# A change to a kernel

A Trainium2 kernel in raw Bass. Each change is traced through the code before it is run; then its result is given, and at the end why.

## The inputs

From the reference program:

~~~python
D_MODEL = 1024
BATCH = 1
SEQ = 256
DEPTH = 2
HEAD_DIM = 64
HEADS_A = 8
HEADS_B = 8
HEADS_C = 8
WIDTH = HEADS_A * HEAD_DIM
N_BRANCH = 3
ROPE_DIM = HEAD_DIM // 4
ROPE_THETA = 500000.0
MOBA_BLOCK = 256
MOBA_TOPK = 3
MOBA_Q_CHUNK = 32
IDX_HEADS = 8
IDX_DIM = 64
DSA_TOPK_MAX = 256
Q_BLOCK = 128
RMS_EPS = 1e-6
SECTION_SIZES = (
    WIDTH, WIDTH, WIDTH, WIDTH,
    WIDTH, WIDTH, WIDTH, WIDTH,
    WIDTH, WIDTH, WIDTH, WIDTH,
    IDX_HEADS * IDX_DIM, IDX_DIM, IDX_HEADS,
    HEADS_C,
    N_BRANCH * D_MODEL,
)
D_IN = sum(SECTION_SIZES)
SPLIT_POINTS = tuple(int(v) for v in np.cumsum(SECTION_SIZES)[:-1])
CTX_LEN = 256
GRID_W = 64
D_FF = 2816
N_MOD = 9
EPS = 1e-6
ROPE_BASE = 10000.0
MLA_HEADS = 8
MLA_NOPE = 64
MLA_ROPE = 32
MLA_V = 64
MLA_Q_LORA = 384
MLA_KV_LORA = 256
CONV_CH = 512
CONV_WIDTH = 31
GQA_HEADS = 8
GQA_KV_HEADS = 2
NA_HEADS = 8
WIN_H = 8
WIN_W = 16
EVEN_KV_COLS = MLA_KV_LORA + MLA_ROPE
EVEN_CONV_OFF = EVEN_KV_COLS + MLA_Q_LORA
def setup_inputs(seed=0):
    out = dict(first_inputs(seed))
    for name, value in second_inputs(seed + 1).items():
        if name != "x":
            out[name + "_2"] = value
    return out
def setup_inputs(seed=0):
    import zlib
    import numpy as np
    out = dict(_drawn_inputs(seed))
    spreads = {}
    factors = {'norm_gain': 3.953,
     'l0_mod_b_2': 3.499,
     'l0_ffn1_norm_2': 8.0,
     'l0_mix_norm_2': 8.0,
     'l0_mla_q_norm_2': 8.0,
     'l0_mla_w_uq_2': 3.094,
     'l0_mla_kv_norm_2': 8.0,
     'l0_mla_q_gain_2': 8.0,
     'l0_mla_k_gain_2': 8.0,
     'l0_conv_glu_b_2': 28.393,
     'l0_conv_dw_b_2': 27.893,
     'l0_conv_ln_g_2': 36.499,
     'l0_conv_ln_b_2': 41.616,
     'l0_ffn2_norm_2': 8.0,
     'l1_mod_b_2': 4.111,
     'l1_ffn1_norm_2': 8.0,
     'l1_mix_norm_2': 8.0,
     'l1_gqa_q_gain_2': 8.0,
     'l1_gqa_k_gain_2': 21.458,
     'l1_na_q_gain_2': 8.0,
     'l1_na_k_gain_2': 23.554,
     'l1_na_rpb_2': 64.0,
     'l1_ffn2_norm_2': 32.73}
    for name, (base, spread) in spreads.items():
        noise = np.random.default_rng([zlib.crc32(name.encode()), seed]).standard_normal(out[name].shape)
        drawn = base * np.exp(spread * noise) if base else spread * noise
        out[name] = __import__('jax').numpy.asarray(drawn.astype(out[name].dtype))
    for name, factor in factors.items():
        out[name] = (out[name] * factor).astype(out[name].dtype)
    return out
~~~

## The kernel

This version passes the check below. Parts that the changes do not touch are left out, as marked.

~~~python
from contextlib import ExitStack, contextmanager
import numpy as np
import concourse.bass as bass
from concourse import mybir
from concourse.alu_op_type import AluOpType as ALU
ACT = mybir.ActivationFunctionType
F32 = mybir.dt.float32
F32R = mybir.dt.float32r
AX_X = mybir.AxisListType.X
P = 128
D = 1024
KD = D // P
SEQ = 256
CTX = 256
TOK = SEQ + CTX
# ... lines 16 to 18 left out
WIDTH = HEADS * HD
KW = WIDTH // P
D_FF = 2816
KF = D_FF // P
KH = KF // 2
# ... lines 24 to 33 left out
SLOTS = 4
SLOT = KD * 256
BANKS = 8
ROTATING = 6
BANK = 512
PARTS = 4
# ... lines 40 to 55 left out
def fillers(nm):
# ... lines 57 to 60 left out
    if nm.startswith("b1"):
        l = int(nm[3])
        for j in range(12):
            out[j + 1].append(("merge", l, j))
    elif nm == "b2.0.att":
        for at, kind in ((1, "mean"), (2, "center"), (3, "square"), (4, "var"), (12, "root"), (13, "scale"), (14, "silu")):
            out[at].append((kind, 0, 0))
# ... lines 68 to 74 stand in the diff
            out[at].append(("split", 1, c))
    return out
def weight_plan():
    plan = []
# ... lines 79 to 92 left out
        for br in range(2):
# ... lines 94 to 96 left out
        for part in "qkvg":
# ... lines 98 to 100 left out
    for l in range(2):
# ... lines 102 to 116 left out
        fill(f"b2.{l}.att")
        plan += [(f"b2.{l}.out", 4, KD * 256)]
        if l == 0:
            mods("b2.0.n2")
        ffn(f"b2.{l}.ffn2")
# ... lines 122 to 128 stand in the diff
    for name, n in items:
        out[name] = (at, n)
        at += n
    return out, at
# ... lines 133 to 151 left out
    def __init__(self, before=None):
        self.before = before
# ... lines 154 to 160 left out
    def step(self, sem, label=None):
        n = self.count[sem.name] = self.count.get(sem.name, 0) + 1
        self.last = (sem.name, n, self.loop_name)
        for name in (label, self.next_label):
            if name is not None:
                assert name not in self.book.labels, name
                self.book.labels[name] = self.last
        self.next_label = None
        if self.loop_name is None:
            return n
        return self.turn * self.stride(self.loop_name, sem.name) + n
    def name_last(self, label):
        self.book.labels[label] = self.last
    def name_next(self, label):
        self.next_label = label
    def stride(self, loop, sem):
        return self.book.before.strides[loop, sem] if self.book.before else 1
    def at(self, label, shift=0, it=None):
        sem, n, loop = self.book.before.labels[label]
        if loop is None:
            return self.sems[sem], n
        stride = self.stride(loop, sem)
        if it is None and loop == self.loop_name:
            return self.sems[sem], self.turn * stride + (n + shift * stride)
        return self.sems[sem], n + (self.book.before.turns[loop] - 1 if it is None else it) * stride
    def new(self, label, shift=0, it=None):
        if self.book.before is None:
            return False
        sem, n, loop = self.book.before.labels[label]
        if self.loop_name is not None:
            return loop == self.loop_name or self.seen.get(sem, 0) < n
        value = self.at(label, shift, it)[1]
        if self.seen.get(sem, 0) >= value:
            return False
        self.seen[sem] = value
        return True
    @contextmanager
    def loop(self, engine, name, turns, first=0):
        before = dict(self.count)
# ... lines 200 to 210 left out
def program(nc, book, weights, d_const, d_param, d_x, d_ctx, d_bias, d_out):
    plan = weight_plan()
    stage_of, start = [], {}
# ... lines 214 to 217 left out
    chunks_of, piece_of, n_pieces = {}, {}, 0
# ... lines 219 to 223 left out
    with ExitStack() as ctx:
        def sb(name, shape):
            return ctx.enter_context(nc.sbuf_tensor(name, shape, F32))
        SLAB = 31880
        slab_at = (nc.sbuf_base + 63) // 64 * 64
# ... lines 229 to 235 left out
        h_hi, h_lo = (ffn_part(f"h_{n}", KD, TOK) for n in ("hi", "lo"))
        hidden_hi, hidden_lo = (ffn_part(f"hidden_{n}", KH, TOK) for n in ("hi", "lo"))
        w_hi, w_lo = (ffn_part(f"w_{n}", PARTS, KH * P) for n in ("hi", "lo"))
        ring_at = (nc.sbuf_base + 31) // 32 * 32
        wring = sb("wring", [P, SLOTS, SLOT])
        ring_lo = nc.alloc_sbuf_tensor_at("ring_lo", [P, SLOTS, SLOT], F32R, offset=ring_at)
# ... lines 242 to 253 left out
        AREAS = ((2 * KD * TOK, 2 * KD * TOK + 2 * KH * TOK), (2 * KD * TOK + 2 * KH * TOK + PARTS * KH * P, SLAB))
# ... lines 255 to 260 left out
        landed = [ctx.enter_context(nc.semaphore(f"weights_landed{i}")) for i in range(SLOTS)]
# ... lines 262 to 273 left out
        class Space:
            def __init__(self):
                self.at = [a for a, _ in AREAS]
            def take(self, *shape, area=0):
                n = int(np.prod(shape))
                v = slab[:, self.at[area]:self.at[area] + n]
                self.at[area] += n
                assert self.at[area] <= AREAS[area][1], (area, self.at)
                if len(shape) == 2:
                    v = v.rearrange("p (a b) -> p a b", a=shape[0])
                if len(shape) == 3:
                    v = v.rearrange("p (a b c) -> p a b c", a=shape[0], b=shape[1])
                return v
        def flat(v):
            return v.rearrange("p a b -> p (a b)")
        s1 = Space()
        qT = [s1.take(KW, SEQ) for _ in range(3)]
# ... lines 291 to 297 stand in the diff
        qiT = slab[:, probs_at:probs_at + KW * SEQ].rearrange("p (a b) -> p a b", a=KW)
        work = slab[:, probs_at + KW * SEQ:probs_at + KW * SEQ + 2 * BANK].rearrange("p (a b) -> p a b", a=2)
        more_gates = s1.take(4, SEQ, area=1)
# ... lines 301 to 306 stand in the diff
        fz = s1.take(4, 16, area=1)
        csT = s1.take(SEQ, area=1)
        cq = s1.take(QT, 8, area=1)
        top8 = s1.take(8, area=1)
# ... lines 311 to 347 left out
        def slot_of(c):
            return wring[:, c % SLOTS, :]
# ... lines 350 to 358 left out
        def units_of(kind):
            out = []
            if kind in ("moba", "dsa", "fox"):
                br = ("moba", "dsa", "fox").index(kind)
                for pair in range(4):
                    lanes = []
                    for half in range(2):
                        rows, hh = slice(HD * half, HD * half + HD), 2 * pair + half
                        lanes.append(dict(head=hh, rows=rows, mms=[
                            [(qT[br][rows, pair, 0:P], kT[br][rows, pair, 0:P])],
                            [(qT[br][rows, pair, P:SEQ], kT[br][rows, pair, :])]],
                            v=[vv[br][:, t, HD * hh:HD * hh + HD] for t in range(2)]))
# ... lines 371 to 377 stand in the diff
                return [(m_qn[rows, hh // 2, q], m_kn[rows, hh // 2, keys]),
                        (m_qr[a:a + 32, hh // 4, q], m_kr[a:a + 32, keys])]
            if kind == "mla_lat":
                for pair in range(4):
                    for q in range(QT):
                        out.append(dict(
# ... lines 384 to 388 left out
                            first=q == 0, last=q == 1, dst=(h_hi[:, pair, 0:SEQ], h_lo[:, pair, 0:SEQ]), gate=None))
            if kind == "mla_ctx":
                for pair in range(4):
                    out.append(dict(
# ... lines 393 to 398 left out
                        first=True, last=True, dst=(h_hi[:, pair, SEQ:TOK], h_lo[:, pair, SEQ:TOK]), gate=None))
            if kind in ("gqa", "na"):
                for j in range(4):
                    o = j + 4 * (kind == "na")
                    for q in range(QT):
# ... lines 404 to 411 left out
                        out.append(dict(
                            kind=kind, pair=j, q=q, lanes=lanes, blocks=[(0, TOK)], width=TOK,
                            av=[(i, slice(P * i, P * i + P), slice(P * q, P * q + P)) for i in range(4)],
                            first=q == 0, last=q == 1, dst=(h_hi[:, o, 0:SEQ], h_lo[:, o, 0:SEQ]), gate=None))
# ... lines 416 to 469 left out
        def piece_number(nm, half, i=0):
            return piece_of[start[f"{nm}_in0"][0]] + half * PIECES + i
        def tile_number(nm, half, t=0):
# ... lines 473 to 477 left out
        def raw_piece(c, i):
            if i < 2 * KH:
                return slot_of(c)[:, 0:KD * 256].rearrange("p (k n) -> p k n", n=256)[:, :, P * (i % 2):P * (i % 2) + P]
            return slot_of(c)[:, 0:KH * P].rearrange("p (k n) -> p k n", n=P)
        def part_piece(parts, q, i):
            n = KD if i < 2 * KH else KH
            return parts[:, q % PARTS, 0:n * P].rearrange("p (k n) -> p k n", n=P)
        def mixer_hi(q):
# ... lines 486 to 491 stand in the diff
            if nm in ("b1.0", "b1.1"):
# ... lines 493 to 499 stand in the diff
            E = Engine(book, sems)
            sp.dma_start(prm[:, :], d_param).then_inc(s_first, 16)
            sp.dma_start(cst[:, 0:EARLY], d_const[:, 0:EARLY]).then_inc(s_first, 16)
            for i in range(2):
                sp.dma_start(x[:, KH_X * i:KH_X * i + KH_X, 0:SEQ], d_x[:, KH_X * i:KH_X * i + KH_X, :]).then_inc(s_x, 16)
            for c, s in enumerate(stage_of):
                first = max(a for a in start[s] if a <= c)
# ... lines 507 to 512 left out
                if k >= lead + SLOTS:
                    if k > lead + SLOTS:
                        continue
                    with E.loop(sp, s, turns, first=1) as it:
                        for u in range(SLOTS):
                            if E.new(f"w{first + lead + u}", shift=-1):
                                sp.wait_ge(*E.at(f"w{first + lead + u}", shift=-1))
                            sp.dma_start(slot_of(first + lead + u)[:, 0:w],
                                         weights[s][bass.ds(it * SLOTS + (lead + u), 1), :, :].rearrange("a p w -> (a p) w"))\
                              .then_inc(landed[(first + lead + u) % SLOTS], 16)
# ... lines 523 to 527 left out
                sp.dma_start(slot_of(c)[:, 0:w], weights[s][base, :, :]).then_inc(landed[c % SLOTS], 16)
# ... lines 529 to 532 left out
                if s == "b2.1.in" and k == 4:
                    if E.new("b2.1.ffn1_out.x7"):
                        sp.wait_ge(*E.at("b2.1.ffn1_out.x7"))
                    for r in range(4):
                        for hh in range(HEADS):
                            q, part = divmod(r, 2)
# ... lines 539 to 546 left out
        def _(pe):
            E = Engine(book, sems)
            state = dict(c=0, bank=0, o=0, rotating=BANKS)
            occupant = {}
            def take(label, rotating=None, fixed=None):
                rotating = rotating or state["rotating"]
                b = state["bank"] % rotating if fixed is None else fixed
                if fixed is None:
                    state["bank"] = (b + 1) % rotating
                if b in occupant:
                    if E.new(occupant[b] + "'"):
                        pe.wait_ge(*E.at(occupant[b] + "'"))
                occupant[b] = label
                book.banks[label] = b
                return psum[:, b, :]
# ... lines 562 to 568 left out
            def features(nm, c, w, cols, rhs, N, tiles, first=0, rotating=None):
                per = BANK // N
                wv = w[:, 0:len(rhs) * cols].rearrange("p (k n) -> p k n", n=cols)
                for t in range(tiles):
                    if t % per == 0:
                        label = f"{nm}.{first + t // per}"
                        acc = take(label, rotating)
                    for k, (r, lab) in enumerate(rhs):
                        if t == 0 and lab:
                            if E.new(lab):
                                pe.wait_ge(*E.at(lab))
                        mm = product(acc[:, N * (t % per):N * (t % per) + N], wv[:, k, P * t:P * t + P], r, k, len(rhs))
                    if t % per == per - 1 or t == tiles - 1:
                        if t == tiles - 1 and c is not None:
                            E.name_next(f"w{c}")
                        mm.then_inc(projected, 1)
                        E.step(projected, label)
            def features3(nm, c, rhs, N, tiles, first=0, rotating=None, close=True):
                per = BANK // N
                lo = mixer_lo(c)
                for t in range(tiles):
                    q = piece_of[c] + t
                    if t % per == 0:
                        label = f"{nm}.{first + t // per}"
                        acc = take(label, rotating)
                    out = acc[:, N * (t % per):N * (t % per) + N]
                    pe.wait_ge(weights_split, q + 1)
                    for k, (r_hi, r_lo, ready) in enumerate(rhs):
                        if t == 0 and ready:
                            if E.new(ready):
                                pe.wait_ge(*E.at(ready))
                        nc.tensor.matmul(out, mixer_hi(q)[:, k, :], r_hi, start=(k == 0), stop=False)
                        nc.tensor.matmul(out, mixer_hi(q)[:, k, :], r_lo, start=False, stop=False)
                        mm = nc.tensor.matmul(out, lo[:, k, P * t:P * t + P], r_hi, start=False, stop=(k == len(rhs) - 1))
                    if t == tiles - 1 and close:
                        E.name_next(f"w{c}")
                    mm.then_inc(piece_multiplied, 1)
                    E.step(piece_multiplied, label if t % per == per - 1 or t == tiles - 1 else None)
            def tokens3(nm, c, lhs, halves, toks, first=0, close=True):
# ... lines 608 to 610 left out
                lo = mixer_lo(c)
                pe.wait_ge(weights_split, piece_of[c] + halves[-1] + 1)
                for i, t in enumerate(toks):
# ... lines 614 to 618 left out
                    last = close and i == len(toks) - 1
                    for k, (l_hi, l_lo, ready) in enumerate(lhs):
                        if ready:
                            if E.new(ready):
                                pe.wait_ge(*E.at(ready))
                        hi = w_hi[:, q % PARTS:q % PARTS + len(halves), P * k:P * k + P]
                        nc.tensor.matmul(out2, l_hi[:, P * t:P * t + P], hi, start=(k == 0), stop=False)
                        mm = nc.tensor.matmul(out2, l_lo[:, P * t:P * t + P], hi, start=False, stop=False)
                        if last and k == len(lhs) - 1 and len(halves) == 2:
                            mm.then_inc(piece_multiplied, 1)
# ... lines 629 to 631 left out
                    if last:
                        E.name_next(f"w{c}")
                        mm.then_inc(piece_multiplied, 1)
                        E.step(piece_multiplied, label)
# ... lines 636 to 641 stand in the diff
                wv = w[:, 0:len(lhs) * cols].rearrange("p (k n) -> p k n", n=cols)
                for t in range(ntok):
                    if t % per == 0:
                        label = f"{nm}.{first + t // per}"
# ... lines 646 to 835 left out
            def conv_sums(what):
                acc = take(f"b2.0.conv.{what}", ROTATING)
                for t in range(4):
                    ready = f"b2.0.conv.{'y' if what == 'mean' else 'sq'}{t}"
# ... lines 840 to 844 left out
            def conv_spread(what):
                acc = take(f"b2.0.conv.{what}", ROTATING)
                ready = "b2.0.conv.mean'" if what == "center" else "b2.0.conv.root"
# ... lines 848 to 892 left out
            def ffn(nm, nn, N):
# ... lines 894 to 930 left out
                for half in range(2):
# ... lines 932 to 957 left out
                    for o in range(KD):
# ... lines 959 to 963 left out
                        ready = [3 * (tile + k + 1) for k in range(KH)] if o == 0 else None
# ... lines 965 to 998 left out
            def rotate_pieces(nm):
                for H in head_norms(nm)[0]:
                    if H["rope"]:
                        N = H["rope"][2]
                        rotate(f"{H['name']}.r", H["view"][:, 0:N], "rot_pair", f"{H['name']}.n", N)
            pe.wait_ge(s_first, 32)
            for l in range(2):
# ... lines 1006 to 1009 left out
                def rotate_bank(br, i):
                    part, buf = (("q", qT[br]), ("k", kT[br]))[i // 2]
# ... lines 1012 to 1063 left out
                mm.then_inc(multiplied, 1)
                E.step(multiplied, f"{nm}.cs")
                branch_projections(2, "vg")
                attention(f"{nm}.att")
# ... lines 1068 to 1081 stand in the diff
            rhs = normed("b2.0.nm", TOK)
            state["rotating"] = 7
            for j in range(7):
                if j == 5:
# ... lines 1086 to 1096 left out
            def up_tile(label, view, wv, cols, rhs):
                acc = take(label)
                for k, (r, ready) in enumerate(rhs):
                    if E.new(ready):
                        pe.wait_ge(*E.at(ready))
# ... lines 1102 to 1139 left out
            for j in range(4):
                c, w = next_chunk()
                features3("b2.0.out", c, [(h_hi[:, k, :], h_lo[:, k, :], mixed_ready("b2.0", k)) for k in range(KD)],
                          TOK, 2, first=2 * j)
# ... lines 1144 to 1180 left out
            for j in range(4):
                c, w = next_chunk()
                features3("b2.1.out", c, [(h_hi[:, k, 0:SEQ], h_lo[:, k, 0:SEQ], mixed_ready("b2.1", k)) for k in range(KD)],
                          SEQ, 2, first=j)
# ... lines 1185 to 1188 left out
        def _(act):
# ... lines 1190 to 1195 left out
            def norm(nm, ahead=None):
                N = NORM_N[nm]
# ... lines 1198 to 1211 left out
            def context_squares():
                act.wait_ge(s_ctx, 16)
                for k in range(KD):
                    if k >= 4:
                        if E.new(f"context.c{k - 4}"):
                            act.wait_ge(*E.at(f"context.c{k - 4}"))
                    A(squares[:, k % 4, 0:CTX], x[:, k, SEQ:TOK], ACT.Square).then_inc(rooted, 1)
                    act.wait_ge(rooted, E.step(rooted, f"context.sq{k}"))
                A(rs[2 * GW:P, 0:P], bank("context.sum")[2 * GW:P, 0:P], ACT.Sqrt, scale=1.0 / D, bias=C("eps")[2 * GW:P, :]).then_inc(rooted, 1)
                act.wait_ge(rooted, E.step(rooted, "context.sum'"))
# ... lines 1222 to 1241 left out
                act.wait_ge(rooted, E.step(rooted, "joint.sum'"))
            def round_piece(c, i):
                q = piece_of[c] + i
# ... lines 1245 to 1250 stand in the diff
                    round_piece(c, i)
            def mixer_ahead(nm):
                return lambda i: round_piece(*piece_ahead(nm, i))
# ... lines 1254 to 1259 left out
            def modulate(nm, l, which, N, ahead):
# ... lines 1261 to 1265 left out
                for k in range(KD):
# ... lines 1267 to 1273 left out
                    A(h_hi[:, k, 0:N], squares[:, k % 4, 0:N], ACT.Copy).then_inc(shifted, 1)
                    act.wait_ge(shifted, E.step(shifted, f"{nm}.hi{k}"))
# ... lines 1276 to 1367 left out
            def ffn(nm, N, beside=None):
                def gate(half, i, turn=None):
# ... lines 1370 to 1436 left out
            for l in range(2):
# ... lines 1438 to 1466 left out
                for j in range(2):
                    lab = f"{nm}.qi{j}.0"
                    A(flat(qiT[:, 2 * j:2 * j + 2, :]), bank(lab), ACT.Copy).then_inc(copied, 1)
# ... lines 1470 to 1472 left out
                A(kiT, bank(lab, SEQ), ACT.Copy).then_inc(copied, 1)
                act.wait_ge(copied, E.step(copied, lab + "'"))
                lab = f"{nm}.wl.0"
                A(flat(wl), bank(lab, 32), ACT.Copy).then_inc(copied, 1)
# ... lines 1477 to 1484 left out
                for hh in range(HEADS):
                    if hh >= 2:
                        if E.new(f"{nm}.isc{hh - 2}"):
                            act.wait_ge(*E.at(f"{nm}.isc{hh - 2}"))
                    lab = f"{nm}.ix{hh}"
                    A(work[:, hh % 2, 0:CAUSAL], bank(lab, CAUSAL), ACT.Relu).then_inc(copied, 1)
# ... lines 1491 to 1496 stand in the diff
            rows_beside("b2.0.n1")
            ffn("b2.0.ffn1", TOK, "b2.0.n1")
            norm("b2.0.nm", mixer_ahead("b2.0.nm"))
            modulate("b2.0.nm", 0, 1, TOK, mixer_ahead("b2.0.nm"))
            rows_beside("b2.0.nm")
            projections = chunks_of["b2.0.in"]
            dst = [m_ckv[:, 0, :], m_ckv[:, 1, :], m_kr, m_cq[:, 0, :], m_cq[:, 1, :], m_cq[:, 2, :]]
            for i in range(6):
                lab = f"b2.0.in.{i}"
                A(dst[i], bank(lab), ACT.Copy).then_inc(copied, 1)
# ... lines 1507 to 1573 left out
            dst = [g_ck] + [g_nk[:, t, :] for t in range(4)]
# ... lines 1575 to 1648 left out
        def _(dve):
# ... lines 1650 to 1655 left out
            def norm(nm, gain=None, to=None, ahead=None, early=True):
                N = NORM_N[nm]
# ... lines 1658 to 1667 left out
            def joint_norm(nm, ahead):
# ... lines 1669 to 1692 left out
                for k in range(KD):
                    V.scalar_tensor_tensor(out=x[:, k, 0:SEQ], in0=x[:, k, 0:SEQ], scalar=R("final", k, 1), in1=scale,
                                           op0=ALU.mult, op1=ALU.mult).then_inc(normed, 1)
                    dve.wait_ge(normed, E.step(normed, "final.rs'" if k == KD - 1 else None))
            def scaled(nm, gain, to, ahead, early=True):
                N = NORM_N[nm]
                scale = psum[:, E.bank(f"{nm}.rs"), 0:N]
                for k in range(KD + 2):
# ... lines 1701 to 1703 left out
                    if k >= 2 and ahead:
                        plain = h_plain[:, k - 2, :] if gain is not None and to is None else squares[:, (k - 2) % 4, 0:N]
                        if E.new(f"{nm}.hi{k - 2}"):
                            dve.wait_ge(*E.at(f"{nm}.hi{k - 2}"))
                        V.tensor_tensor(h_lo[:, k - 2, 0:N], plain, h_hi[:, k - 2, 0:N].bitcast(F32), ALU.subtract).then_inc(normed, 1)
                        dve.wait_ge(normed, E.step(normed, f"{nm}.h{k - 2}"))
                    if k < KD:
                        if to == "joint":
                            V.scalar_tensor_tensor(out=squares[:, k % 4, 0:SEQ], in0=x[:, k, 0:SEQ], scalar=gain[:, k:k + 1],
                                                   in1=scale[:, 0:SEQ], op0=ALU.mult, op1=ALU.mult).then_inc(normed, 1)
                            E.step(normed)
                            V.tensor_tensor(squares[:, k % 4, SEQ:TOK], x[:, k, SEQ:TOK], scale[:, SEQ:TOK], ALU.mult).then_inc(normed, 1)
                            dve.wait_ge(normed, E.step(normed, f"{nm}.t{k}"))
                        elif gain is not None:
                            V.scalar_tensor_tensor(out=h_plain[:, k, :], in0=x[:, k, 0:N], scalar=gain[:, k:k + 1], in1=scale,
                                                   op0=ALU.mult, op1=ALU.mult).then_inc(normed, 1)
                            dve.wait_ge(normed, E.step(normed, f"{nm}.t{k}"))
                        else:
                            V.tensor_tensor(squares[:, k % 4, 0:N], x[:, k, 0:N], scale, ALU.mult).then_inc(normed, 1)
                            dve.wait_ge(normed, E.step(normed, f"{nm}.t{k}"))
                        if k == KD - 1:
# ... lines 1725 to 1730 stand in the diff
                E.step(weights_split)
            def split_chunk(c):
                for i in range(2):
                    split_piece(c, i)
# ... lines 1735 to 1744 left out
            def prepare(nm, l, which, gain):
                a = 24 * which + 8
                V.scalar_tensor_tensor(out=mscale[:, :, :].rearrange("p a b -> p (a b)"),
                                       in0=mods[:, l, a:a + 8, :].rearrange("p a b -> p (a b)"), scalar=1.0,
                                       in1=R(gain), op0=ALU.add, op1=ALU.mult).then_inc(scales_prepared, 1)
                dve.wait_ge(scales_prepared, E.step(scales_prepared, f"{nm}.mscale"))
            def rope(nm, view, cos, sin, lab, N):
# ... lines 1752 to 1755 left out
                V.tensor_tensor(b, b, sin, ALU.mult).then_inc(roped, 1)
                dve.wait_ge(roped, E.step(roped))
                V.tensor_tensor(view, view, cos, ALU.mult).then_inc(roped, 1)
# ... lines 1759 to 1761 left out
            def attention(nm):
# ... lines 1763 to 1765 left out
                for t in range(n + 3):
                    if t < n:
                        u = units[t]
                        G, st = len(u["blocks"]), stat[:, t % 4, :]
                        for i, lane in enumerate(u["lanes"]):
# ... lines 1771 to 1785 left out
                            if u["kind"] == "na":
                                V.tensor_tensor(S[:, 0:SEQ], S[:, 0:SEQ], g_bias[:, 2 * lane["head"] + u["q"], :], ALU.add).then_inc(probs_ready, 1)
                                dve.wait_ge(probs_ready, E.step(probs_ready))
                            for g, (a, w) in enumerate(u["blocks"]):
                                at = G * i + g
                                V.tensor_reduce(st[:, at:at + 1], S[:, a:a + w], AX_X, ALU.max, negate=True).then_inc(probs_ready, 1)
                                dve.wait_ge(probs_ready, E.step(probs_ready, f"{nm}.mx{t}.{i}" if g == G - 1 else None))
# ... lines 1793 to 1795 left out
                    if 1 <= t <= n:
# ... lines 1797 to 1801 left out
                        V.reciprocal(st[:, 8:8 + 2 * G], st[:, 4:4 + 2 * G]).then_inc(probs_ready, 1)
                        dve.wait_ge(probs_ready, E.step(probs_ready))
                        for i in range(2):
                            for g, (a, w) in enumerate(u["blocks"]):
                                pv, at = probs[:, v % 3, BANK * i + a:BANK * i + a + w], 8 + G * i + g
                                V.tensor_scalar(pv, pv, st[:, at:at + 1], None, ALU.mult).then_inc(probs_ready, 1)
                                dve.wait_ge(probs_ready, E.step(probs_ready, f"{nm}.p{v}.{i}" if g == G - 1 else None))
# ... lines 1809 to 1813 left out
                    if t >= 3:
                        v = t - 3
                        u = units[v]
                        if u["first"]:
                            state["ol"] = f"{nm}.O{v}"
# ... lines 1819 to 1831 stand in the diff
                i, k = divmod(n, TAPS)
                out = m_yc[:, i, :].rearrange("p (g s) -> p g s", g=2)
                src, wk = m_y[:, i, :, k:k + SEQ], R("dw_w", TAPS * i + k, 1)
                if k == 0:
                    V.tensor_scalar(out, src, wk, R("dw_b", i, 1), ALU.mult, ALU.add).then_inc(tap_added, 1)
# ... lines 1837 to 1840 left out
            def split_weights(nm, half, i, turn=None):
# ... lines 1842 to 1844 left out
                if turn is None:
                    dve.wait_ge(weights_rounded, q + 1)
                else:
                    dve.wait_ge(weights_rounded, turn * 8 + (q + 1))
                V.tensor_tensor(part_piece(w_lo, q, i), raw_piece(c, i), part_piece(w_hi, q, i).bitcast(F32),
                                ALU.subtract).then_inc(weights_split, 1)
                E.step(weights_split, f"w{c}" if i >= 2 * KH or i % 2 else None)
            def ffn(nm, l, N, which):
                a = 24 * which + 16
                V.tensor_scalar(mscale[:, :, :].rearrange("p a b -> p (a b)"),
                                mods[:, l, a:a + 8, :].rearrange("p a b -> p (a b)"), 0.5, None, ALU.mult).then_inc(scales_prepared, 1)
                dve.wait_ge(scales_prepared, E.step(scales_prepared))
                def hidden(half, i, turn=None):
# ... lines 1858 to 1861 left out
                    if turn is None:
                        dve.wait_ge(gated, m + 1)
                        dve.wait_ge(piece_multiplied, q + 1)
                        hi, lo = hidden_hi[:, t, 0:N], hidden_lo[:, t, 0:N]
                        ahead = 0
                    else:
                        dve.wait_ge(gated, turn * SLOTS + (m + 1))
                        dve.wait_ge(piece_multiplied, turn * 8 + (q + 1))
                        hi, lo = (v[:, bass.ds(turn * SLOTS + t, 1), 0:N].rearrange("p a b -> p (a b)")
# ... lines 1871 to 1948 left out
            for l in range(2):
# ... lines 1950 to 1952 left out
                def rope_bank(br, i):
                    part, buf = (("q", qT[br]), ("k", kT[br]))[i // 2]
# ... lines 1955 to 1991 left out
                for hh in range(HEADS):
# ... lines 1993 to 1996 left out
                    for q in range(QT):
# ... lines 1998 to 2000 left out
                        last = f"{nm}.isc{hh}" if q == 1 else None
# ... lines 2002 to 2019 left out
                V.tensor_scalar(dsa_mask, isc, TAKEN / 2, -BLOCKED, ALU.is_le, ALU.mult).then_inc(combined, 1)
# ... lines 2021 to 2027 left out
                for a in (0, HD):
                    V.tensor_scalar(csT[a:a + 8, :], b[a:a + 8, 0:SEQ], -1.0, None, ALU.mult).then_inc(combined, 1)
# ... lines 2030 to 2033 left out
                for n in range(3):
                    for j in range(2):
                        for i in range(2):
# ... lines 2037 to 2041 left out
                            mg, gt = merged[:, k:k + 2, :], gates((KD * n + k) // 2)
                            b = b.rearrange("p (a b) -> p a b", a=2)
                            V.scalar_tensor_tensor(out=mg if n == 0 else gt, in0=gt, scalar=1.0, in1=b,
                                                   op0=ALU.add, op1=ALU.mult).then_inc(combined, 1)
                            dve.wait_ge(combined, E.step(combined, lab + "'"))
# ... lines 2047 to 2052 stand in the diff
                    V.scalar_tensor_tensor(out=xv, in0=bank(lab).rearrange("p (a b) -> p a b", a=2), scalar=0.5, in1=xv,
                                           op0=ALU.mult, op1=ALU.add).then_inc(combined, 1)
# ... lines 2055 to 2060 stand in the diff
            ffn("b2.0.ffn1", 0, TOK, 0)
            add_mod_bias(0, 12, 24)
            prepare("b2.0.nm", 0, 1, "b2.0.mix_norm")
            norm("b2.0.nm", ahead=mixer_ahead("b2.0.nm"), early=False)
            projections = chunks_of["b2.0.in"]
# ... lines 2066 to 2069 left out
            def glu(t):
# ... lines 2071 to 2073 left out
                V.tensor_tensor(m_y[:, t, :, PAD:PAD + SEQ], m_ca[:, t, :].rearrange("p (g s) -> p g s", g=2),
                                m_gate[:, t, :].rearrange("p (g s) -> p g s", g=2), ALU.mult).then_inc(combined, 1)
                dve.wait_ge(combined, E.step(combined, f"b2.0.conv.glu{t}"))
            V.tensor_scalar(R("q_gain_n", 0, 2), R("q_gain_n", 0, 2), 96 ** -0.5, None, ALU.mult).then_inc(combined, 1)
# ... lines 2078 to 2157 left out
def chunked(w, cols):
    k, n = w.shape[0] // P, w.shape[1] // cols
    return np.ascontiguousarray(w.reshape(k, P, n, cols).transpose(2, 1, 0, 3)).reshape(n, P, k * cols)
# ... lines 2161 to 2208 left out
    return np.concatenate([out[n] for n in CONST], 1)
def lay_out(I):
    W = {}
    for l in range(2):
        w = I["w_in"][l]
        for br in range(3):
            for i, part in enumerate("qkvg"):
                a = WIDTH * (4 * br + i)
                W[f"b1.{l}.{part}{br}"] = chunked(w[:, a:a + WIDTH], 256)
        W[f"b1.{l}.qi"] = chunked(w[:, 6144:6656], 256)
# ... lines 2219 to 2225 stand in the diff
        for f in ("ffn1", "ffn2"):
            w2 = g(f + "_w_in").reshape(D, 2, KF, P).transpose(0, 2, 1, 3).reshape(D, 2 * D_FF)
            W[f"b2.{l}.{f}_in0"], W[f"b2.{l}.{f}_in1"] = np.split(chunked(w2, 256), 2)
            for half in range(2):
                W[f"b2.{l}.{f}_out{half}"] = chunked(g(f + "_w_out")[KH * P * half:KH * P * (half + 1)], P)
# ... lines 2231 to 2280 left out
def kernel(**inputs):
    import concourse.bacc as bacc
    from concourse.bass_utils import run_bass_kernel_spmd
    W, arrays = lay_out({n: np.asarray(v) for n, v in inputs.items()})
# ... lines 2285 to 2294 left out
~~~

## The check

Each version is built for the chip and then run in the instruction-level simulator with its race detector on. The run must end, and the outputs must be finite and agree with the reference within bounds. A version can fail by a data race, a semaphore race, a deadlock, NaN or inf, wrong values, a read of memory that it has not written, or a refusal by the build. The simulator fills memory that was never written with NaN and refuses most reads of bytes that still belong to an earlier tile. The race detector takes semaphore waits and drains, with what follows from them, as order. Queue order serves between TensorE's matmuls and transposes, except in the row-tile case below; on another engine it does not order a compute instruction's write after an earlier compute instruction's read, whatever the distance. It also counts as data races, when nothing orders them, two engines on one PSUM bank and 32-partition quadrant, reads included; two matmuls from different row tiles of one tiling mode into one bank and quadrant; and two Pool instructions in which different Q7 cores both read or both write the same 16 partitions, the cores being counted from each operand's start partition. A wait on an engine's compute instruction covers its earlier compute instructions. Most reads of SBUF or PSUM bytes last written under another tensor's name are refused, padding included.

## Change 1, to the kernel above

~~~diff
--- before.py
+++ after.py
@@ -68,7 +68,7 @@
         for at, c in ((12, 0), (13, 1)):
             out[at].append(("split", 0, c))
     if nm.startswith("b1"):
-        for c in range(1, 12):
+        for c in range(1, 14):
             out[c].append(("split", l, c))
     if nm == "b2.1.att":
         for at, c in ((2, 0), (4, 1)):
@@ -122,7 +122,7 @@
     return plan
 def split_stage(s):
     return ".ffn" in s or s in ("b2.0.in", "b2.0.out", "b2.1.in", "b2.1.out") or s[0:3] == "b1." and s[5:] in (
-        "merge",) + tuple(f"{part}{br}" for part in "qkvg" for br in range(3))
+        "merge", "branch", "out") + tuple(f"{part}{br}" for part in "qkvg" for br in range(3))
 LOOPED = {s: (n % SLOTS, n // SLOTS) for s, n, _ in weight_plan() if "_in" in s}
 def columns(items):
     at, out = 0, {}
@@ -291,7 +291,11 @@
         kT = [s1.take(KW, SEQ) for _ in range(3)]
         values_at = s1.at[0]
         vv = [s1.take(QT, WIDTH) for _ in range(3)]
-        gg = [s1.take(KW, SEQ, area=i // 2) for i in range(3)]
+        gates_at = []
+        gg = []
+        for i in range(3):
+            gates_at.append(s1.at[i // 2])
+            gg.append(s1.take(KW, SEQ, area=i // 2))
         probs_at = s1.at[1]
         probs1 = s1.take(3, 2 * BANK, area=1)
         probsT1 = flat(squares[:, :, :]).rearrange("p (a b) -> p a b", a=2)
@@ -301,6 +305,15 @@
         kiT = s1.take(SEQ, area=1)
         merged = slab[:, values_at:values_at + KD * SEQ].rearrange("p (a b) -> p a b", a=KD)
         oT = gg
+        def rounded(name, at, *shape):
+            return nc.alloc_sbuf_tensor_at(name, [P] + list(shape), F32R, offset=slab_at + 4 * at)
+        keys_at = AREAS[0][0] + 3 * KW * SEQ
+        heads_lo = [rounded(f"heads_lo{i}", at, KW, SEQ) for i, at in enumerate(gates_at)]
+        heads_hi2 = rounded("heads_hi2", keys_at + KW * SEQ, KW, SEQ)
+        merged_lo = rounded("merged_lo", values_at, KD, SEQ)
+        merged_hi = [rounded("merged_hi0", values_at + KD * SEQ, KW, SEQ), rounded("merged_hi1", keys_at + 2 * KW * SEQ, KW, SEQ)]
+        def heads_hi(br, pair):
+            return heads_hi2[:, pair, :] if br == 2 else h_hi[:, 4 * br + pair, SEQ:TOK]
         isc = s1.take(CAUSAL, area=1)
         dsa_mask = s1.take(CAUSAL, area=1)
         wl = s1.take(QT, 16, area=1)
@@ -371,7 +384,8 @@
                     out.append(dict(
                         kind=kind, lanes=lanes, blocks=[(0, P), (P, SEQ)], width=CAUSAL,
                         av=[(0, slice(0, SEQ), slice(0, SEQ)), (1, slice(SEQ, CAUSAL), slice(P, SEQ))],
-                        first=True, last=True, dst=oT[br][:, pair, :], gate=gg[br][:, pair, :]))
+                        first=True, last=True, dst=(oT[br][:, pair, :], heads_hi(br, pair), heads_lo[br][:, pair, :]),
+                        gate=gg[br][:, pair, :]))
             def mla_parts(hh, q, keys):
                 rows = slice(HD * (hh % 2), HD * (hh % 2) + HD)
                 a = 32 * (0, 2, 1, 3)[hh % 4]
@@ -486,6 +500,10 @@
             return w_hi[:, q % PARTS, 0:KD * P].rearrange("p (k n) -> p k n", n=P)
         def mixer_lo(c):
             return ring_lo[:, c % SLOTS, :].rearrange("p (k n) -> p k n", n=256)
+        def branch_part(c, i):
+            return slice(KW * 256 * i, KW * 256 * i + KW * 256)
+        def last_chunks(l):
+            return chunks_of[f"b1.{l}.branch"] + chunks_of[f"b1.{l}.out"]
         def branch_chunks(l):
             return [c for br in range(3) for part in "qkvg" for c in chunks_of[f"b1.{l}.{part}{br}"]] + chunks_of[f"b1.{l}.merge"]
         def piece_ahead(nm, i):
@@ -493,7 +511,7 @@
                 return branch_chunks(int(nm[3]))[i // 2], i % 2
             return chunks_of[nm.replace(".nm", ".in")][i // 2], i % 2
         def attended_split(nm, l, c):
-            return (chunks_of[f"b1.{l}.merge"] if nm.startswith("b1") else chunks_of[nm.replace("att", "out")])[c]
+            return (chunks_of[f"b1.{l}.merge"] + last_chunks(l)[0:2] if nm.startswith("b1") else chunks_of[nm.replace("att", "out")])[c]
         block = ctx.enter_context(nc.Block())
         @block.sync
         def _(sp):
@@ -636,6 +654,26 @@
                     elif i % per == per - 1 or i == len(toks) - 1:
                         mm.then_inc(projected, 1)
                         E.step(projected, label)
+            def branch_features(nm, c, rhs):
+                for i in range(2):
+                    q = piece_of[c] + i
+                    label = f"{nm}.{i}"
+                    acc = take(label)
+                    hi = w_hi[:, q % PARTS, 0:KW * 256].rearrange("p (k n) -> p k n", n=256)
+                    lo = ring_lo[:, c % SLOTS, branch_part(c, i)].rearrange("p (k n) -> p k n", n=256)
+                    pe.wait_ge(weights_split, q + 1)
+                    for t in range(2):
+                        out, cols = acc[:, SEQ * t:SEQ * t + SEQ], slice(P * t, P * t + P)
+                        for k, (r_hi, r_lo, ready) in enumerate(rhs):
+                            if E.new(ready):
+                                pe.wait_ge(*E.at(ready))
+                            nc.tensor.matmul(out, hi[:, k, cols], r_hi, start=(k == 0), stop=False)
+                            nc.tensor.matmul(out, hi[:, k, cols], r_lo, start=False, stop=False)
+                            mm = nc.tensor.matmul(out, lo[:, k, cols], r_hi, start=False, stop=(k == KW - 1))
+                    if i == 1:
+                        E.name_next(f"w{c}")
+                    mm.then_inc(piece_multiplied, 1)
+                    E.step(piece_multiplied, label)
             def tokens(nm, c, w, cols, a, b, lhs, ntok, first=0, close=True):
                 n = b - a
                 per = BANK // n
@@ -1068,14 +1106,15 @@
                 for n in range(3):
                     for j in range(2):
                         c, w = next_chunk()
-                        features(f"{nm}.y{n}{j}", c, w, 512, [(oT[n][:, k, :], f"{nm}.att.o{4 * n + k}") for k in range(KW)],
-                                 SEQ, 4)
+                        branch_features(f"{nm}.y{n}{j}", c, [(heads_hi(n, k), heads_lo[n][:, k, :], f"{nm}.att.o{4 * n + k}")
+                                                             for k in range(KW)])
                 for j in range(4):
                     c, w = next_chunk()
                     if l == 1:
                         for k in (2 * j, 2 * j + 1):
                             context_sums(k)
-                    features(f"{nm}.out{j}", c, w, 256, [(merged[:, k, :], f"{nm}.mg{k // 2}") for k in range(KD)], SEQ, 2)
+                    features3(f"{nm}.out{j}", c, [(merged_hi[k // KW][:, k % KW, :], merged_lo[:, k, :], f"{nm}.ml{k // 2}")
+                                                  for k in range(KD)], SEQ, 2)
             joint_norm("b2.0.n1")
             ffn("b2.0.ffn1", "b2.0.n1", TOK)
             norm("b2.0.nm")
@@ -1245,6 +1284,9 @@
                 act.wait_ge(landed[c % SLOTS], 16 * (c // SLOTS + 1))
                 if q >= PARTS:
                     act.wait_ge(piece_multiplied, q - PARTS + 1)
+                if ".branch" in stage_of[c]:
+                    A(w_hi[:, q % PARTS, 0:KW * 256], slot_of(c)[:, branch_part(c, i)], ACT.Copy).then_inc(weights_rounded, 1)
+                    return
                 A(mixer_hi(q), slot_of(c).rearrange("p (k n) -> p k n", n=256)[:, :, P * i:P * i + P], ACT.Copy).then_inc(weights_rounded, 1)
             def round_chunk(c):
                 for i in range(2):
@@ -1491,6 +1533,15 @@
                     act.wait_ge(copied, E.step(copied, lab + "'"))
                 copy_branch(2, "kvg")
                 attention(f"{nm}.att")
+                last = last_chunks(l)
+                for m in range(2, 10):
+                    round_chunk(last[m])
+                    if 5 <= m < 9:
+                        k = 2 * (m - 5)
+                        if E.new(f"{nm}.mg{m - 5}"):
+                            act.wait_ge(*E.at(f"{nm}.mg{m - 5}"))
+                        A(merged_hi[k // KW][:, k % KW:k % KW + 2, :], merged[:, k:k + 2, :], ACT.Copy).then_inc(copied, 1)
+                        act.wait_ge(copied, E.step(copied, f"{nm}.mh{m - 5}"))
             context_squares()
             joint_norm(ffn_ahead("b2.0.ffn1"))
             modulate("b2.0.n1", 0, 0, TOK, ffn_ahead("b2.0.ffn1"))
@@ -1725,6 +1776,12 @@
                             E.name_last(f"{nm}.rs'")
             def split_piece(c, i):
                 q = piece_of[c] + i
+                if ".branch" in stage_of[c]:
+                    dve.wait_ge(weights_rounded, q + 1)
+                    V.tensor_tensor(ring_lo[:, c % SLOTS, branch_part(c, i)], slot_of(c)[:, branch_part(c, i)],
+                                    w_hi[:, q % PARTS, 0:KW * 256].bitcast(F32), ALU.subtract).then_inc(weights_split, 1)
+                    E.step(weights_split)
+                    return
                 raw = slot_of(c).rearrange("p (k n) -> p k n", n=256)[:, :, P * i:P * i + P]
                 dve.wait_ge(weights_rounded, q + 1)
                 V.tensor_tensor(mixer_lo(c)[:, :, P * i:P * i + P], raw, mixer_hi(q).bitcast(F32), ALU.subtract).then_inc(weights_split, 1)
@@ -1819,13 +1876,19 @@
                         if u["last"]:
                             o = bank(state["ol"], SEQ)
                             if u["gate"] is not None:
-                                V.tensor_tensor(u["dst"], o, u["gate"], ALU.mult).then_inc(probs_ready, 1)
+                                raw, hi, lo = u["dst"]
+                                V.tensor_tensor(raw, o, u["gate"], ALU.mult).then_inc(probs_ready, 1)
+                                dve.wait_ge(probs_ready, E.step(probs_ready, state["ol"] + "'"))
+                                V.tensor_copy(hi, raw).then_inc(probs_ready, 1)
+                                dve.wait_ge(probs_ready, E.step(probs_ready))
+                                V.tensor_tensor(lo, raw, hi.bitcast(F32), ALU.subtract).then_inc(probs_ready, 1)
+                                dve.wait_ge(probs_ready, E.step(probs_ready))
                             else:
                                 hi, lo = u["dst"]
                                 V.tensor_copy(hi, o).then_inc(probs_ready, 1)
                                 dve.wait_ge(probs_ready, E.step(probs_ready))
                                 V.tensor_tensor(lo, o, hi.bitcast(F32), ALU.subtract).then_inc(probs_ready, 1)
-                            dve.wait_ge(probs_ready, E.step(probs_ready, state["ol"] + "'"))
+                                dve.wait_ge(probs_ready, E.step(probs_ready, state["ol"] + "'"))
                             E.name_last(f"{nm}.o{v}")
             state = {}
             def tap(n):
@@ -2047,6 +2110,14 @@
                             if n:
                                 V.tensor_tensor(mg, mg, gt, ALU.add).then_inc(combined, 1)
                                 dve.wait_ge(combined, E.step(combined, f"{nm}.mg{k // 2}" if n == 2 else None))
+                            if n == 2:
+                                if E.new(f"{nm}.mh{k // 2}"):
+                                    dve.wait_ge(*E.at(f"{nm}.mh{k // 2}"))
+                                V.tensor_tensor(merged_lo[:, k:k + 2, :], mg, merged_hi[k // KW][:, k % KW:k % KW + 2, :].bitcast(F32),
+                                                ALU.subtract).then_inc(combined, 1)
+                                E.step(combined, f"{nm}.ml{k // 2}")
+                            if 2 * n + j < 6:
+                                split_piece(last_chunks(l)[2 * n + j + 2], i)
                 for j in range(4):
                     lab = f"{nm}.out{j}.0"
                     xv = x[:, 2 * j:2 * j + 2, 0:SEQ]
@@ -2055,6 +2126,8 @@
                     dve.wait_ge(combined, E.step(combined, lab + "'"))
                     for k in (2 * j, 2 * j + 1):
                         E.name_last(f"{nm}.out.x{k}")
+                    if j < 2:
+                        split_chunk(last_chunks(l)[8 + j])
             add_mod_bias(0, 0, 12)
             prepare("b2.0.n1", 0, 0, "b2.0.ffn1_norm")
             joint_norm("b2.0.n1", ffn_ahead("b2.0.ffn1"))
@@ -2219,7 +2292,8 @@
         ki = w[:, 6656:6720]
         W[f"b1.{l}.misc"] = chunked(np.concatenate([ki, ki, w[:, 6720:6736]], 1), 144)
         W[f"b1.{l}.merge"] = chunked(w[:, 6736:], 256)
-        W[f"b1.{l}.branch"] = np.concatenate([chunked(I["w_branch"][l, n], 512) for n in range(3)])
+        W[f"b1.{l}.branch"] = np.concatenate([chunked(I["w_branch"][l, n], 256) for n in range(3)]).reshape(6, 2, P, KW * 256)\
+            .transpose(0, 2, 1, 3).reshape(6, P, KW * 512)
         W[f"b1.{l}.out"] = chunked(I["w_out"][l], 256)
         g = lambda n: I[f"l{l}_{n}_2"]
         W[f"mod{l}"] = chunked(g("mod_w"), 256)
~~~

### Trace

1. Hunks in order.
- `fillers`: b1 attention splits go from c = 1..11 to 1..13.
- `split_stage`: "branch" and "out" become split stages, two pieces per chunk.
- Views: `heads_lo` over `gg`, `heads_hi2` over `kT[1]`, `merged_lo` over `merged`, and `merged_hi` over `vv[2]` and `kT[2]`.
- `units_of`: `dst` becomes a triple.
- Helpers: `branch_part`, `last_chunks`, and a longer `attended_split`.
- PE: `branch_features` is added, and `out` goes through `features3` on label `ml`.
- ACT: a branch case in `round_piece`, and a loop over `last[2..9]` that also writes `merged_hi` with label `mh`.
- DVE: a branch case in `split_piece`, a three-op evacuation, a wait on `mh`, `merged_lo` with label `ml`, and splits of `last[2..9]`.
- `lay_out`: the branch weights are reordered.

2. Addresses, in words. KH = 11, so area 0 is 8192 to 19456 and area 1 starts at 25088. `qT` takes 8192–11264, `kT` 11264–14336, `vv` 14336–17408, `gg[0..1]` 17408–19456, and `gg[2]` 25088–26112. `keys_at` = 8192 + 3072 = 11264, the start of `kT`. `heads_hi2` = 12288–13312 is `kT[1]`, `merged_hi1` = 13312–14336 is `kT[2]`, `merged_hi0` = 16384–17408 is `vv[2]`, and `merged_lo` = 14336–16384 is exactly `merged`. No view leaves area 0 or `gg[2]`.

3. Is `kT[1]` still read when `heads_hi2` is written? The first such write is unit 8 (fox, pair 0), after DVE has its O bank. The scores of units 4–7, the only attention users of `kT[1]`, stand earlier in PE order, so the wait for O8 covers them. The locations behind `gates(...)` are left out and nothing is concluded about them.

4. Evacuation: `V.tensor_tensor(raw, o, u["gate"], ALU.mult)` is followed by a wait, the copy to `hi` by a wait, then `lo` over `raw` at the same bytes, element on element, and a last wait before `E.name_last(f"{nm}.o{v}")`. PE waits on that label, so it sees `hi` and `lo` under their own names. `h_hi[:, 4*br+pair, SEQ:TOK]` is disjoint from columns 0:SEQ, which the merge projections read. The early naming of the O bank's release is sound, as only the first op reads PSUM.

5. Branch weights. Each chunk is 4·512 = 2048 words = SLOT, and piece i is words 1024i to 1024i+1024. ACT rounds into `w_hi[:, q % 4, 0:1024]` (room 1408), DVE subtracts in place in the ring, and PE reads both after `weights_split >= q + 1`. The host transposition puts piece i of chunk 2n+j at columns 512j + 256i, matching label `y{n}{j}.{i}`. Layouts agree.

6. Counts. `branch_features` steps `piece_multiplied` once per i, and `features3` once per t with two tiles, so there are two per chunk. The added pieces per layer are 20, a multiple of PARTS = 4, so later residues do not move. `w{c}` is now named on the second piece's step, after PE has finished with the slot.

7. Attention fillers. Chunk index 12 (`last[0]`) is rounded at step 12, and its reuse of `w_hi` needs merge 10, issued at step 11. Index 13 at step 13 needs merge 11 at step 12. This is the same distance as index 11 needing merge 9 at step 10. Closed.

8. After attention, name the pieces of `last[m]` as 2m and 2m+1, relative to base B. `round_piece` waits `act.wait_ge(piece_multiplied, q - PARTS + 1)`, so rounding `last[m]` requires both pieces of `last[m-2]` to be multiplied.
 - m = 2: needs `last[0]`, split during attention. DVE after y00 splits `last[2]`.
 - m = 4: needs `last[2]`, split by DVE at n=0, j=0. Runs.
 - m = 5: rounds `last[5]` after `last[3]`, then waits `mg0`. That needs y20.0, from `last[4]`, split at n=1, j=0. Runs, and `mh0` is given.
 - m = 6: rounds `last[6]` (out chunk 0) after `last[4]`, both pieces already split. Then `mg1`, `mh1`. DVE, past `mh0`, splits `last[6]` piece 0 after that round. Runs.
 - m = 7: rounds `last[7]` after `last[5]`, which was split at n=1, j=1. Then `mg2`, `mh2`.

9. m = 8: `round_chunk(last[m])` stands before the copy. `last[8]` is out chunk 2, with first piece B+16; the wait is for `piece_multiplied` of B+13, meaning piece B+12, out chunk 0's first tile, has finished. Can PE finish that tile yet?
 - PE calls `features3(f"{nm}.out{j}", ...)` with eight operands, ready on `ml{k // 2}`. The only increment of tile 0 is on `mm`, the k = 7 matmul, which follows the wait for `ml3`.
 - DVE makes `ml3` only after `dve.wait_ge(*E.at(f"{nm}.mh{k // 2}"))` with k = 6, i.e. `mh3`.
 - ACT makes `mh3` with `m - 5` = 3, so at m = 8, after `round_chunk(last[8])`.

 The cycle is: ACT waits for out0 tile 0, PE waits for `ml3`, DVE waits for `mh3`, and `mh3` is behind ACT's wait.

10. Could a guard remove one edge? `E.new` skips a wait only if a value at least as high was already waited on for that semaphore by that engine. `mh3` is the newest of the four `mh` steps on `copied`, and nothing later on ACT can have been seen by DVE. `ml3` is likewise the last `ml` on `combined`. The ACT wait is unguarded save for `q >= PARTS`, true here. With PARTS = 4 and two pieces per chunk there is no spare `w_hi` buffer: pieces B+12 to B+15 hold all four. The cycle is the same on every schedule, already in layer 0.

11. Remaining places. `split_chunk(last_chunks(l)[8 + j])` in the output loop is never reached in layer 0. ACT's copy into `merged_hi` is an fp32 to fp32r rounding from SBUF, legal there, and it reads `merged` after `mg`. `merged_lo` in place is read only by PE after `ml`.

12. Weighing: memory reuse and weight layout close on the printed lines. The circular wait of step 9 needs no particular timing and comes before any layer output exists. The forecast is a hang at the fourth merged pair of layer 0.

Verdict before the run: it deadlocks (chance of passing: 3 in 100).

### Result

The version deadlocked.

~~~text
DeadlockException: Deadlock detected!
simulate(): machine quiescent with 56 timeline(s) still parked — deadlock:
  core 0 I-16704: parked on SemWait { wait: SyncWait { sync_type: semaphore, id: 104, ant_name: Some("piece_multiplied"), wait_mode: sem_ge_imm, wait_value: Some(85), wait_reg: None }, receive_overhead_ns: 8 }
  core 0 I-185: parked on SemWait { wait: SyncWait { sync_type: semaphore, id: 104, ant_name: Some("piece_multiplied"), wait_mode: sem_ge_imm, wait_value: Some(86), wait_reg: None }, receive_overhead_ns: 0 }
  core 0 I-20105: parked on SemWait { wait: SyncWait { sync_type: semaphore, id: 109, ant_name: Some("ffn_added"), wait_mode: sem_ge_imm, wait_value: Some(32), wait_reg: None }, receive_overhead_ns: 35 }
[cut]
~~~

## Trying a fix

Step 9 found it: value 85 is out0's first tile (B = 72), awaited to round `last[8]`; `mh3` must precede that. Layer 1 likely hides the same slip: `context_sums` precedes out0, while `context_squares` follows ACT's loop. The sums therefore move behind the output projections.

~~~diff
--- before.py
+++ after.py
@@ -1111,9 +1111,9 @@
                 for j in range(4):
                     c, w = next_chunk()
-                    if l == 1:
-                        for k in (2 * j, 2 * j + 1):
-                            context_sums(k)
                     features3(f"{nm}.out{j}", c, [(merged_hi[k // KW][:, k % KW, :], merged_lo[:, k, :], f"{nm}.ml{k // 2}")
                                                   for k in range(KD)], SEQ, 2)
+                if l == 1:
+                    for k in range(KD):
+                        context_sums(k)
             joint_norm("b2.0.n1")
             ffn("b2.0.ffn1", "b2.0.n1", TOK)
@@ -1537,10 +1537,10 @@
                 for m in range(2, 10):
                     round_chunk(last[m])
-                    if 5 <= m < 9:
-                        k = 2 * (m - 5)
-                        if E.new(f"{nm}.mg{m - 5}"):
-                            act.wait_ge(*E.at(f"{nm}.mg{m - 5}"))
+                    for pair in {5: (0,), 6: (1,), 7: (2, 3)}.get(m, ()):
+                        k = 2 * pair
+                        if E.new(f"{nm}.mg{pair}"):
+                            act.wait_ge(*E.at(f"{nm}.mg{pair}"))
                         A(merged_hi[k // KW][:, k % KW:k % KW + 2, :], merged[:, k:k + 2, :], ACT.Copy).then_inc(copied, 1)
-                        act.wait_ge(copied, E.step(copied, f"{nm}.mh{m - 5}"))
+                        act.wait_ge(copied, E.step(copied, f"{nm}.mh{pair}"))
             context_squares()
             joint_norm(ffn_ahead("b2.0.ffn1"))
~~~

At m = 7 ACT has rounded `last[7]`, so DVE can split it and reach `mg3`; `mh3` then precedes the round of `last[8]`. In layer 1 PE finishes out3 before it asks for context squares, which ACT starts after rounding `last[9]`; neither wait closes a cycle. Bank order changes, but `take` tracks occupants. The left-out lines of `context_sums` and of `gates` remain the risk, smaller than the case for passing. Chance of passing: 76 in 100.

The patched version passed the check.

The run confirms that the two reorderings together satisfy the check; they were not tested apart, and the patched version was not run on a chip. The patch cures the circular wait and keeps the split products. It gives up the interleaving of `context_sums` with layer 1's output projections. That first hunk rests on a guess at left-out waits, since the failing run stopped in layer 0. The printed code shows no further place to mend.

## Why change 1 failed

The rule comes from the code's own waits: a refill of `w_hi` must not precede an operand copy on the same engine when the product that frees the buffer needs that copy. Before the change, the branch and output weights were not rounded, and PE read `merged` directly, so ACT had neither task after attention.

A chip would hang too: the Trainium skill's page on debugging hangs lists unsatisfiable semaphore waits as a cause.

The trace in hindsight. The verdict was right. Step 9 decided it, and step 10 correctly rejected an `E.new` escape and a spare `w_hi` buffer.

The trace did not reach the layer 1 order of `context_squares()` against `context_sums`. The patched version moves the sums, but no run showed a cycle there by itself.

Step 3 set aside the left-out `gates(...)` locations, and step 7 takes filler timing partly from lines not printed. The failing run settles the circular wait only. The patched version keeps the memory overlays of steps 2 to 4 and passes, which fits their being sound.

To carry over. When one engine both refills a small rotating buffer and produces operands for the consumer that frees it, write out each refill's wait value and check that every operand that this engine makes for the awaited tile, directly or through another engine, is issued before that refill.
